# Rebalance the S5 output rotation, the hidden-state split and the router-to-expert handoff across engines

A Trainium2 kernel in raw Bass, reviewed for correctness before it was run.

## The reference

~~~python
import jax, jax.numpy as jnp
from jax import lax
import numpy as np
D_MODEL = 1024
BATCH = 1
SEQ = 256
DEPTH = 1
CHUNK = 64
SB_HEADS = 8
SB_HEAD_DIM = 64
SB_WIDTH = SB_HEADS * SB_HEAD_DIM
Q_BLOCK = 128
S5_WIDTH = D_MODEL // 2
S5_GROUP = 16
S5_GROUPS = S5_WIDTH // S5_GROUP
S5_STATE = 64
S5_DT_MIN = 1e-3
S5_DT_MAX = 1e-1
N_EXPERTS = 32
TOP_K = 4
D_FF = D_MODEL
SWIGLU_LIMIT = 7.0
SWIGLU_ALPHA = 1.702
RMS_EPS = 1e-5
OFF_K = SB_WIDTH
OFF_V = 2 * SB_WIDTH
OFF_U = 3 * SB_WIDTH
OFF_GA = OFF_U + S5_WIDTH
OFF_GB = OFF_GA + D_MODEL
IN_WIDTH = OFF_GB + D_MODEL
kernel_name = "hybrid_stickbreak_s5_moe_block"
def rmsnorm(x, g):
    xf = x.astype(jnp.float32)
    return xf * lax.rsqrt(jnp.mean(xf * xf, axis=-1, keepdims=True) + RMS_EPS) * g.astype(jnp.float32)
def split_heads(t):
    b, l, _ = t.shape
    return t.reshape(b, l, SB_HEADS, SB_HEAD_DIM).transpose(0, 2, 1, 3)
def stick_breaking_attention(q, k, v):
    scale = SB_HEAD_DIM ** -0.5
    seq = q.shape[2]
    outs = []
    for start in range(0, seq, Q_BLOCK):
        end = start + Q_BLOCK
        qb = q[:, :, start:end]
        kb = k[:, :, :end]
        vb = v[:, :, :end]
        z = jnp.einsum('bhqd,bhkd->bhqk', qb, kb).astype(jnp.float32) * scale
        before = jnp.arange(end)[None, :] < jnp.arange(start, end)[:, None]
        log_keep = jnp.where(before, jax.nn.log_sigmoid(-z), 0.0)
        later = lax.cumsum(log_keep, axis=3, reverse=True) - log_keep
        w = jnp.where(before, jnp.exp(jax.nn.log_sigmoid(z) + later), 0.0)
        outs.append(jnp.einsum('bhqk,bhkd->bhqd', w, vb.astype(jnp.float32)))
    return jnp.concatenate(outs, axis=2)
def s5_mixer(u, lam_re, lam_im, b_re, b_im, c_re, c_im, d_skip, log_step, w_glu):
    f32 = jnp.float32
    bsz, seq, _ = u.shape
    uf = u.astype(f32).reshape(bsz, seq, S5_GROUPS, S5_GROUP)
    lam = lax.complex(lam_re.astype(f32), lam_im.astype(f32))
    step = jnp.exp(log_step.astype(f32))[:, None]
    lam_bar = jnp.exp(lam * step)
    b_mat = lax.complex(b_re.astype(f32), b_im.astype(f32))
    b_bar = ((lam_bar - 1.0) / lam)[:, :, None] * b_mat
    bu = jnp.einsum('gph,blgh->blgp', b_bar, uf)
    decay = jnp.broadcast_to(lam_bar, (1, seq, S5_GROUPS, S5_STATE))
    def combine(left, right):
        a_l, s_l = left
        a_r, s_r = right
        return a_l * a_r, a_r * s_l + s_r
    _, states = lax.associative_scan(combine, (decay, bu), axis=1)
    c_mat = lax.complex(c_re.astype(f32), c_im.astype(f32))
    y = jnp.real(jnp.einsum('ghp,blgp->blgh', c_mat, states)) + d_skip.astype(f32) * uf
    y = jax.nn.gelu(y.reshape(bsz, seq, S5_WIDTH))
    return y * jax.nn.sigmoid(y @ w_glu)
def moe_ffn(h, w_router, b_router, w_up, b_up, w_down, b_down):
    bsz, seq, d = h.shape
    t = h.reshape(bsz * seq, d)
    logits = (t @ w_router + b_router).astype(jnp.float32)
    top_val, top_idx = lax.top_k(logits, TOP_K)
    top_w = jax.nn.softmax(top_val, axis=-1)
    gates = jnp.sum(jax.nn.one_hot(top_idx, N_EXPERTS, dtype=jnp.float32) * top_w[..., None], axis=1)
    out = jnp.zeros((bsz * seq, d), jnp.float32)
    for e in range(N_EXPERTS):
        hid = t @ w_up[e] + b_up[e]
        glu = jnp.minimum(hid[:, :D_FF], SWIGLU_LIMIT)
        lin = jnp.clip(hid[:, D_FF:], -SWIGLU_LIMIT, SWIGLU_LIMIT)
        act = glu * jax.nn.sigmoid(SWIGLU_ALPHA * glu) * (lin + 1.0)
        out = out + gates[:, e:e + 1] * (act @ w_down[e] + b_down[e])
    return out.reshape(bsz, seq, d)
def setup_inputs(seed: int = 0) -> dict:
    key = jax.random.key(seed)
    ks = jax.random.split(key, 24)
    f32 = jnp.float32
    def nrm(k, shape, scale):
        return jax.random.normal(k, shape, f32) * scale
    L = DEPTH
    G, P, H = S5_GROUPS, S5_STATE, S5_GROUP
    n_idx = jnp.arange(P, dtype=f32)
    return {
        "x": nrm(ks[0], (BATCH, SEQ, D_MODEL), 1.0),
        "norm_mix": 1.0 + nrm(ks[1], (L, D_MODEL), 0.02),
        "w_in": nrm(ks[2], (L, D_MODEL, IN_WIDTH), D_MODEL ** -0.5),
        "s5_lam_re": -0.5 + nrm(ks[3], (L, G, P), 0.01),
        "s5_lam_im": jnp.pi * n_idx + nrm(ks[4], (L, G, P), 0.01),
        "s5_b_re": nrm(ks[5], (L, G, P, H), (2 * H) ** -0.5),
        "s5_b_im": nrm(ks[6], (L, G, P, H), (2 * H) ** -0.5),
        "s5_c_re": nrm(ks[7], (L, G, H, P), (2 * P) ** -0.5),
        "s5_c_im": nrm(ks[8], (L, G, H, P), (2 * P) ** -0.5),
        "s5_d": nrm(ks[9], (L, G, H), 1.0),
        "s5_log_step": jax.random.uniform(ks[10], (L, G), f32, float(np.log(S5_DT_MIN)), float(np.log(S5_DT_MAX))),
        "w_glu": nrm(ks[11], (L, S5_WIDTH, S5_WIDTH), S5_WIDTH ** -0.5),
        "w_branch_sb": nrm(ks[12], (L, SB_WIDTH, D_MODEL), SB_WIDTH ** -0.5),
        "w_branch_s5": nrm(ks[13], (L, S5_WIDTH, D_MODEL), S5_WIDTH ** -0.5),
        "w_out": nrm(ks[14], (L, D_MODEL, D_MODEL), D_MODEL ** -0.5),
        "norm_ffn": 1.0 + nrm(ks[15], (L, D_MODEL), 0.02),
        "w_router": nrm(ks[16], (L, D_MODEL, N_EXPERTS), D_MODEL ** -0.5),
        "b_router": nrm(ks[17], (L, N_EXPERTS), 0.01),
        "w_up": nrm(ks[18], (L, N_EXPERTS, D_MODEL, 2 * D_FF), D_MODEL ** -0.5),
        "b_up": nrm(ks[19], (L, N_EXPERTS, 2 * D_FF), 0.01),
        "w_down": nrm(ks[20], (L, N_EXPERTS, D_FF, D_MODEL), D_FF ** -0.5),
        "b_down": nrm(ks[21], (L, N_EXPERTS, D_MODEL), 0.01),
        "norm_final": 1.0 + nrm(ks[22], (D_MODEL,), 0.02),
    }
def reference(x, norm_mix, w_in, s5_lam_re, s5_lam_im, s5_b_re, s5_b_im, s5_c_re, s5_c_im,
              s5_d, s5_log_step, w_glu, w_branch_sb, w_branch_s5, w_out, norm_ffn,
              w_router, b_router, w_up, b_up, w_down, b_down, norm_final):
    bsz, seq, _ = x.shape
    for l in range(DEPTH):
        h = rmsnorm(x, norm_mix[l])
        proj = h @ w_in[l]
        q = split_heads(proj[..., :OFF_K])
        k = split_heads(proj[..., OFF_K:OFF_V])
        v = split_heads(proj[..., OFF_V:OFF_U])
        u = proj[..., OFF_U:OFF_GA]
        gate_sb = jax.nn.sigmoid(proj[..., OFF_GA:OFF_GB])
        gate_s5 = jax.nn.sigmoid(proj[..., OFF_GB:])
        y_sb = stick_breaking_attention(q, k, v).transpose(0, 2, 1, 3).reshape(bsz, seq, SB_WIDTH)
        y_s5 = s5_mixer(u, s5_lam_re[l], s5_lam_im[l], s5_b_re[l], s5_b_im[l], s5_c_re[l], s5_c_im[l],
                        s5_d[l], s5_log_step[l], w_glu[l])
        merged = gate_sb * (y_sb @ w_branch_sb[l]) + gate_s5 * (y_s5 @ w_branch_s5[l])
        x = x + (merged @ w_out[l]).astype(x.dtype)
        h = rmsnorm(x, norm_ffn[l])
        x = x + moe_ffn(h, w_router[l], b_router[l], w_up[l], b_up[l], w_down[l], b_down[l]).astype(x.dtype)
    return rmsnorm(x, norm_final).astype(x.dtype)
_drawn_inputs = setup_inputs
def setup_inputs(seed=0):
    import zlib
    import numpy as np
    out = dict(_drawn_inputs(seed))
    spreads = {}
    factors = {'s5_lam_re': 200.0,
     'b_up': 8.0,
     'b_down': 8.0,
     'norm_final': 22.55,
     's5_lam_im': 2.929,
     's5_b_re': 8.423,
     's5_b_im': 6.307,
     's5_c_re': 2.849,
     's5_c_im': 2.716}
    for name, (base, spread) in spreads.items():
        noise = np.random.default_rng([zlib.crc32(name.encode()), seed]).standard_normal(out[name].shape)
        drawn = base * np.exp(spread * noise) if base else spread * noise
        out[name] = __import__('jax').numpy.asarray(drawn.astype(out[name].dtype))
    for name, factor in factors.items():
        out[name] = (out[name] * factor).astype(out[name].dtype)
    return out
~~~

## The kernel before

This version passed the check below.

Parts that the change does not touch are left out, as marked.

~~~python
from contextlib import ExitStack
import concourse.bass as bass
from concourse import mybir
F32 = mybir.dt.float32
BF16 = mybir.dt.bfloat16
I32 = mybir.dt.int32
U32 = mybir.dt.uint32
ALU = mybir.AluOpType
ACT = mybir.ActivationFunctionType
AX = mybir.AxisListType
P = 128
T = 256
NT = T // P
D = 1024
KC = D // P
HEADS, HD = 8, 64
GROUPS, GCH, NSTATE = 32, 16, 64
PAIRS = GROUPS // 2
CW = 4
E = 32
TOPK = 4
FF = 1024
SLOTS = 64
MAXR = T // SLOTS
NV = MAXR * E + 1
UPC = KC
DNC = KC // 2
RING = UPC + DNC
RW = 2 * FF
EPS = 1e-5
LIMIT, ALPHA = 7.0, 1.702
TWO_PI = 6.283185307179586
PI_A = 6.28125
PI_B = 0.0019353071693331003
PI_C = 1.02520991e-11
MAGIC = 12582912.0
GELU_C = 0.044715
GELU_S = 1.5957691216057308
NOT_ROUTED = 4096.0
GROUP_ORDER = [3, 0, 1, 2, 4, 5, 6, 7]
NHALF = 2 * len(GROUP_ORDER)
WIN_SLOTS = 4
UNITS = 2 * NHALF
S5_FROM, S5_STEPS = 8, PAIRS + 2
ATT_FROM, ATT_STEPS = 13, HEADS + 2
# ... lines 46 to 50 left out
def build(nc, x, norm_mix, w_in, s5_lam_re, s5_lam_im, s5_b_re, s5_b_im, s5_c_re, s5_c_im, s5_d,
# ... lines 52 to 54 left out
    with ctx:
        def sb(name, shape, dt=F32):
            return ctx.enter_context(nc.sbuf_tensor(name, shape, dt))
        def sem(name):
            return ctx.enter_context(nc.semaphore(name))
# ... lines 60 to 68 left out
        BT = sb("BT", [P, 2, 4, P])
        c_region = sb("c_region", [P, 1536])
        CT = c_region[:, :].rearrange("p (w c n) -> p w c n", w=3, c=4)
# ... lines 72 to 141 left out
        bank = [ctx.enter_context(nc.psum_tensor(f"bank{i}", [P, 512], F32)) for i in range(8)]
# ... lines 143 to 165 left out
        par_done = sem("par_done")
        parT_psum = sem("parT_psum")
        parT_done = sem("parT_done")
        seed_done = sem("seed_done")
# ... lines 170 to 172 left out
        bT_psum = sem("bT_psum")
        bT_done = sem("bT_done")
        hT_psum = sem("hT_psum")
        hT_act = sem("hT_act")
        hT_dve = sem("hT_dve")
        proj_done = sem("proj_done")
        proj_read = sem("proj_read")
        bu_done = sem("bu_done")
        bu_read = sem("bu_read")
        mrot_done = sem("mrot_done")
        scan_done = sem("scan_done")
        pcos_done = sem("pcos_done")
        psin_done = sem("psin_done")
        ys5_psum = sem("ys5_psum")
        ys5_read = sem("ys5_read")
        gelu_arg = sem("gelu_arg")
        gelu_sig = sem("gelu_sig")
        yg_done = sem("yg_done")
        z_psum = sem("z_psum")
        absz_done = sem("absz_done")
        ln_done = sem("ln_done")
        sp_raw = sem("sp_raw")
        sp_done = sem("sp_done")
# ... lines 196 to 206 left out
        merged_sb = sem("merged_sb")
        merged = sem("merged")
        mix_psum = sem("mix_psum")
        x1_done = sem("x1_done")
        h2_done = sem("h2_done")
        h2T_psum = sem("h2T_psum")
        h2T_act = sem("h2T_act")
        h2T_dve = sem("h2T_dve")
        hi_done = sem("hi_done")
        split_done = sem("split_done")
        logit_psum = sem("logit_psum")
        logit_sh = sem("logit_sh")
        exp_done = sem("exp_done")
        mask_done = sem("mask_done")
        rank_psum = sem("rank_psum")
        gates_ready = sem("gates_ready")
        gateT_psum = sem("gateT_psum")
        gateT_done = sem("gateT_done")
        rounds_ready = sem("rounds_ready")
        onehot_ready = sem("onehot_ready")
        gathered = sem("gathered")
        xT_ready = sem("xT_ready")
# ... lines 229 to 246 left out
        MB = [0, 1, 6, 7]
        block = ctx.enter_context(nc.Block())
        @block.sync
        def _(sp):
# ... lines 251 to 282 left out
            for c in (6, 7):
                sp.dma_start(ring[:, c, :], up_chunks[c]).then_inc(chunk_in[c], 16)
            sp.wait_ge(pcos_done, PAIRS)
            sp.wait_ge(psin_done, PAIRS)
            sp.dma_start(out_w, w_out[0].rearrange("(k p) n -> p k n", p=P)).then_inc(mixw_in[3], 16)
            sp.wait_ge(glu_psum, 2)
# ... lines 289 to 339 left out
        def _(pool):
            n = [0]
            def link(ins):
                n[0] += 1
                ins.then_inc(pool_step, 1)
                pool.wait_ge(pool_step, n[0])
            def clear_where(t, pattern, op, base, cm, fill):
                return nc.gpsimd.affine_select(out=t, in_=t, compare_op=op, fill=fill, base=base,
                                               pattern=pattern, channel_multiplier=cm)
            link(nc.gpsimd.memset(ident[:, :], 0.0))
            clear_where(ident[:, :], [[-1, P]], ALU.not_equal, 0, 1, 1.0).then_inc(consts, 1)
            nc.gpsimd.iota(pidx[:, 0:1], pattern=[[0, 1]], base=0, channel_multiplier=1).then_inc(idx_ready, 1)
            link(nc.gpsimd.memset(neg_tri[:, :], -1.0))
            clear_where(neg_tri[:, :], [[-1, P]], ALU.is_ge, 0, 1, 0.0).then_inc(consts, 1)
            nc.gpsimd.memset(neg_ones[:, :], -1.0).then_inc(consts, 1)
            link(nc.gpsimd.memset(tri_bf[:, :], 1.0))
            clear_where(tri_bf[:, :], [[1, P]], ALU.is_gt, 0, -1, 0.0).then_inc(consts, 1)
            nc.gpsimd.memset(ones_bf[:, :], 1.0).then_inc(consts, 1)
            nc.gpsimd.iota(iota_e[:, :], pattern=[[1, E]], base=0, channel_multiplier=0,
                           allow_small_or_imprecise_dtypes=True).then_inc(consts, 1)
            nc.gpsimd.iota(iota_s[:, :], pattern=[[0, 2], [1, SLOTS]], base=0, channel_multiplier=0,
                           allow_small_or_imprecise_dtypes=True).then_inc(consts, 1)
            pool.wait_ge(seed_done, 2)
            build_table(nc.gpsimd, link, slice(PAIRS // 2, PAIRS), tab_pool)
            nc.gpsimd.memset(stat[:, 11:12], 0.0).then_inc(table_pool, 1)
            def rotate_in(j):
                b = j % 2
                t1, t2, m = s5b[:, 0, b, :], s5b[:, 1, b, :], s5b[:, 2, b, :]
                pool.wait_ge(bu_read, 2 * (j + 1))
                if j >= 2:
                    pool.wait_ge(scan_done, 2 * (j - 1))
                nc.gpsimd.tensor_tensor(m[:, 0:T], t1[:, 0:T], t2[:, T:2 * T], ALU.add).then_inc(mrot_done, 1)
                nc.gpsimd.tensor_tensor(m[:, T:2 * T], t1[:, T:2 * T], t2[:, 0:T], ALU.subtract)\
                  .then_inc(mrot_done, 1)
            def rotate_out(j):
                b = j % 2
                sc, p2 = s5b[:, 3, b, :], s5b[:, 5, b, :]
                pool.wait_ge(scan_done, 2 * (j + 1))
                if j >= 2:
                    pool.wait_ge(ys5_psum, j - 1)
                nc.gpsimd.tensor_tensor(p2.rearrange("p (r t) -> p r t", r=2),
                                        sc.rearrange("p (r t) -> p r t", r=2),
                                        sinT[:, j:j + 1, :].to_broadcast([P, 2, T]), ALU.mult)\
                  .then_inc(psin_done, 1)
            def mask_sp(h):
                pool.wait_ge(sp_raw, h + 1)
                spt = att[:, 1, h % 2, :].rearrange("p (i t) -> p i t", t=P)[:, 0:3:2, :]
                clear_where(spt, [[0, 2], [1, P]], ALU.is_gt, 0, -1, 0.0).then_inc(sp_done, 1)
            def mask_w(h):
                pool.wait_ge(w_raw, h + 1)
                wt = att[:, 2, h % 2, :].rearrange("p (i t) -> p i t", t=P)[:, 0:3:2, :]
                clear_where(wt, [[0, 2], [1, P]], ALU.is_gt, 0, -1, 0.0).then_inc(w_done, 1)
            for u in range(UNITS):
                s = s5_step(u)
                if s is not None:
                    if s < PAIRS:
                        rotate_in(s)
                    if 1 <= s <= PAIRS:
                        rotate_out(s - 1)
                t = att_step(u)
                if t is not None:
                    if t < HEADS:
                        mask_sp(t)
                    if 1 <= t <= HEADS:
                        mask_w(t - 1)
            def pick_row(v, e):
                pool.wait_ge(up_done, v)
                nc.gpsimd.tensor_copy(rowsel[0:E, :], ident[0:E, bass.ds(e, 1)].to_broadcast([E, SLOTS]))\
                  .then_inc(bias_row, 1)
            nc.gpsimd.tensor_copy(rowsel[0:E, :], ident[0:E, 0:1].to_broadcast([E, SLOTS])).then_inc(bias_row, 1)
            with pool.Fori(1, E) as e:
                pick_row(e, e)
            pool.wait_ge(rounds_ready, 1)
            rounds = pool.value_load(rounds_i[0:1, 0:1], min_val=1, max_val=MAXR)
            with pool.If(rounds > 1):
                with pool.Fori(1, rounds) as r:
                    with pool.Fori(0, E) as e:
                        pick_row(r * E + e, e)
        @block.scalar
        def _(act):
# ... lines 420 to 423 left out
            def drain_h2T(a):
                act.wait_ge(h2T_psum, 2 * a + 1)
                nc.scalar.activation(hT[:, 0:4, a * P:(a + 1) * P],
                                     bank[2 + 2 * a][:, :].rearrange("p (c t) -> p c t", c=4), ACT.Copy)\
                 .then_inc(h2T_act, 1)
            nsq = [0]
# ... lines 430 to 445 left out
            for b in range(2):
                act.wait_ge(hT_psum, b + 1)
                nc.scalar.activation(hT[:, 2 * b:2 * b + 2, :].rearrange("p c t -> p (c t)"),
                                     bank[b][:, :], ACT.Copy).then_inc(hT_act, 1)
            act.wait_ge(par_in, 64)
            nc.scalar.activation(par[:, 3, 0:2], par[:, 2, 0:2], ACT.Exp).then_inc(step_done, 1)
# ... lines 452 to 456 left out
            def drain_proj(n):
# ... lines 458 to 467 left out
                else:
# ... lines 469 to 471 left out
                    dst, scale = gT[:, c:c + 2, :].rearrange("p c t -> p (c t)"), 1.0
                nc.scalar.activation(dst, src, ACT.Copy, scale=scale).then_inc(proj_read, 1)
            def soften(h):
                a = att[:, 0, h % 2, :]
# ... lines 476 to 484 left out
                nc.scalar.activation(a, a, ACT.Ln, bias=1.0).then_inc(absz_done, 1)
            def weights(h):
                act.wait_ge(expo_psum, h + 1)
                if h >= 2:
                    act.wait_ge(ysb_psum, h - 1)
                nc.scalar.activation(att[:, 2, h % 2, :], bank[2 + h % 2][:, 0:384], ACT.Exp).then_inc(w_raw, 1)
            def drain_ysb(i):
                act.wait_ge(ysb_psum, 2 * i + 2)
                nc.scalar.activation(ysbT[:, i, :], bank[7][:, 0:T], ACT.Copy).then_inc(ysb_done, 1)
            act.wait_ge(parT_psum, 1)
            for u in range(UNITS):
                if u % 2 == 1:
                    drain_proj(u // 2)
                t = att_step(u)
                if t is not None:
                    if t >= 4 and t % 2 == 0:
                        drain_ysb(t // 2 - 2)
                    if t < HEADS:
                        soften(t)
                    if 1 <= t <= HEADS:
                        weights(t - 1)
            drain_ysb(HEADS // 2 - 1)
            act.wait_ge(proj_read, NHALF)
            for i in range(2):
                nc.scalar.activation(gate_region[:, 2048 * i:2048 * (i + 1)],
# ... lines 510 to 515 left out
            for i in range(4):
# ... lines 517 to 520 left out
                if i == 2:
                    drain_h2T(0)
                    act.wait_ge(h2_done, 1)
                    nc.scalar.activation(hbf[:, 0, 0, :], h2[:, 0, :], ACT.Copy).then_inc(hi_done, 1)
            drain_h2T(1)
            act.wait_ge(h2_done, 2)
            nc.scalar.activation(hbf[:, 0, 1, :], h2[:, 1, :], ACT.Copy).then_inc(hi_done, 1)
            for a in range(NT):
                act.wait_ge(logit_sh, a + 1)
                nc.scalar.activation(rt[:, 2, a, :], rt[:, 5, a, :], ACT.Exp).then_inc(exp_done, 1)
            act.wait_ge(gateT_psum, 1)
            nc.scalar.activation(gateT, bank[7][0:E, 0:T], ACT.Copy).then_inc(gateT_done, 1)
            def drain_gather(v):
                act.wait_ge(gathered, v + 1)
                nc.scalar.activation(xT, bank[6][:, :], ACT.Copy).then_inc(xT_ready, 1)
            def expert(v):
                act.wait_ge(glu_ready, v + 1)
                nc.scalar.activation(sig, glu, ACT.Sigmoid, scale=ALPHA).then_inc(sig_ready, 1)
                drain_gather(v + 1)
                act.wait_ge(gsel_psum, v + 1)
                nc.scalar.activation(gsel.rearrange("p a t -> p (a t)"), bank[7][:, 0:T], ACT.Copy)\
                  .then_inc(gsel_ready, 1)
            drain_gather(0)
            with act.Fori(0, E) as v:
                expert(v)
            act.wait_ge(rounds_ready, 1)
            rounds = act.value_load(rounds_i[0:1, 0:1], min_val=1, max_val=MAXR)
            with act.If(rounds > 1):
                with act.Fori(1, rounds) as r:
                    with act.Fori(0, E) as e:
                        expert(r * E + e)
            for i in range(4):
                act.wait_ge(x1_done, 4 + i + 1)
# ... lines 554 to 557 left out
        def _(dve):
# ... lines 559 to 563 left out
            V = nc.vector
# ... lines 565 to 614 left out
            dve.wait_ge(par_done, 1)
            dve.wait_ge(parT_psum, 1)
            V.tensor_copy(parT[:, :, :].rearrange("p i j -> p (i j)"), bank[6][:, 0:5 * PAIRS])\
             .then_inc(parT_done, 1)
# ... lines 619 to 625 left out
            link(V.tensor_copy(gmask[:, 1:4:2], pidx[:, 1:3]))
            link(V.tensor_scalar(gmask[:, 0:3:2], gmask[:, 1:4:2], -1.0, 1.0, ALU.mult, ALU.add))
            dve.wait_ge(bc_in, 64)
            f = [parT[:, 3 + r, :].unsqueeze(2).to_broadcast([P, PAIRS, GCH]) for r in range(2)]
            link(V.tensor_tensor(b_bar[:, 0], b_raw[:, 0], f[0], ALU.mult))
            link(V.tensor_tensor(b_tmp[:, 0], b_raw[:, 1], f[1], ALU.mult))
            link(V.tensor_tensor(b_bar[:, 0], b_bar[:, 0], b_tmp[:, 0], ALU.subtract))
            link(V.tensor_tensor(b_bar[:, 1], b_raw[:, 1], f[0], ALU.mult))
            link(V.tensor_tensor(b_tmp[:, 1], b_raw[:, 0], f[1], ALU.mult))
            link(V.tensor_tensor(b_bar[:, 1], b_bar[:, 1], b_tmp[:, 1], ALU.add))
            for r in range(2):
                for g in range(2):
                    V.tensor_scalar(b_pad[:, r, :, g, :], b_bar[:, r], gmask[:, g:g + 1], None, ALU.mult)\
                     .then_inc(bpad_done, 1)
            for r in range(2):
                for g in range(2):
                    V.tensor_scalar(c_pad[:, r, :, g, :], c_raw[:, r], gmask[:, 2 + g:3 + g], None, ALU.mult)\
                     .then_inc(bpad_done, 1)
            for r in range(2):
                dve.wait_ge(bT_psum, r + 1)
                V.tensor_copy(BT[:, r].rearrange("p c n -> p (c n)"), bank[4 + r][:, :]).then_inc(bT_done, 1)
            dve.wait_ge(bT_psum, 3)
            V.tensor_copy(CT[:, 0].rearrange("p c n -> p (c n)"), bank[7][:, :]).then_inc(bT_done, 1)
            V.tensor_scalar(CT[:, 1].rearrange("p c n -> p (c n)"), bank[7][:, :], -1.0, None, ALU.mult)\
             .then_inc(bT_done, 1)
            dve.wait_ge(bT_psum, 4)
            V.tensor_scalar(CT[:, 2].rearrange("p c n -> p (c n)"), bank[6][:, :], -1.0, None, ALU.mult)\
             .then_inc(bT_done, 1)
            dve.wait_ge(seed_done, 2)
            dve.wait_ge(xn_done, NT)
            build_table(V, link, slice(0, PAIRS // 2), tab_dve)
            V.memset(stat[:, 10:11], 0.0).then_inc(table_dve, 1)
            def two(ap):
                return ap.rearrange("p (r t) -> p r t", r=2)
            def rotate_in(j):
                b = j % 2
# ... lines 662 to 664 left out
                if j >= 2:
                    dve.wait_ge(mrot_done, 2 * (j - 1))
                for i, table in enumerate((cosT, sinT)):
                    V.tensor_tensor(two(s5b[:, i, b, :]), two(bank[4 + b][:, :]),
                                    table[:, j:j + 1, :].to_broadcast([P, 2, T]), ALU.mult)\
                     .then_inc(bu_read, 1)
            def scan(j):
                b = j % 2
                m, sc = s5b[:, 2, b, :], s5b[:, 3, b, :]
                mag = parT[:, 0, j:j + 1].to_broadcast([P, T])
                dve.wait_ge(mrot_done, 2 * (j + 1))
                if j >= 2:
                    dve.wait_ge(psin_done, j - 1)
                    dve.wait_ge(ys5_psum, j - 1)
                for r in range(2):
                    V.tensor_tensor_scan(sc[:, r * T:(r + 1) * T], mag, m[:, r * T:(r + 1) * T], 0.0,
                                         ALU.mult, ALU.add).then_inc(scan_done, 1)
                dve.wait_ge(scan_done, 2 * (j + 1))
                V.tensor_tensor(two(s5b[:, 4, b, :]), two(sc),
                                cosT[:, j:j + 1, :].to_broadcast([P, 2, T]), ALU.mult).then_inc(pcos_done, 1)
            def softplus(h):
                dve.wait_ge(absz_done, 3 * (h + 1))
                if h >= 2:
                    dve.wait_ge(expo_psum, h - 1)
                V.scalar_tensor_tensor(att[:, 1, h % 2, :], bank[2 + h % 2][:, 0:384], 0.0,
                                       att[:, 0, h % 2, :], ALU.max, ALU.add).then_inc(sp_raw, 1)
            def drain_s5(c):
                dve.wait_ge(ys5_psum, CW * (c + 1))
                V.scalar_tensor_tensor(ygT[:, c, :], uT[:, c, :], dcol[:, c:c + 1],
                                       bank[6][:, 0:T], ALU.mult, ALU.add)\
# ... lines 695 to 731 left out
            for q in range(4):
# ... lines 733 to 735 left out
                h = hT[:, 2 * q:2 * q + 2, :].rearrange("p c t -> p (c t)")
                V.tensor_tensor(h, h, mrg[:, q % 2, :], ALU.add).then_inc(merged, 1)
            def drain_h2T(a):
                dve.wait_ge(h2T_psum, 2 * a + 2)
                V.tensor_copy(hT[:, 4:8, a * P:(a + 1) * P],
                              bank[3 + 2 * a][:, :].rearrange("p (c t) -> p c t", c=4)).then_inc(h2T_dve, 1)
            lg, mk, ex, gt, rk, scr = (rt[:, i] for i in range(6))
            dve.wait_ge(rw_in, 32)
            dve.wait_ge(consts, 7)
            def route(a):
                dve.wait_ge(logit_psum, a + 1)
                link(V.tensor_tensor(lg[:, a, :], bank[0 + a][:, 0:E], br[:, :], ALU.add))
                link(V.max(rtop[:, a, :], lg[:, a, :]))
                V.tensor_scalar(scr[:, a, :], lg[:, a, :], rtop[:, a, 0:1], None, ALU.subtract)\
                 .then_inc(logit_sh, 1)
                link(V.max_index(ridx[:, a, :], rtop[:, a, :], lg[:, a, :]))
                link(V.tensor_copy(ridxf[:, a, :], ridx[:, a, :]))
                link(V.tensor_tensor(hits[:, a], iota_e[:, :].unsqueeze(1).to_broadcast([P, TOPK, E]),
                                     ridxf[:, a, 0:TOPK].unsqueeze(2).to_broadcast([P, TOPK, E]), ALU.is_equal))
                link(V.tensor_reduce(mk[:, a, :], hits[:, a].rearrange("p k e -> p e k"), AX.X, ALU.add))
                V.tensor_copy(mask_bf[:, a, :], mk[:, a, :]).then_inc(mask_done, 1)
            for i in range(4):
                a, c = i // 2, i % 2
                dve.wait_ge(mix_psum, i + 1)
                V.tensor_tensor(xres[:, a, c * 512:(c + 1) * 512], xres[:, a, c * 512:(c + 1) * 512],
                                bank[MB[i]][:, :], ALU.add).then_inc(x1_done, 1)
                if i % 2 == 1:
                    norm(NT + a, h2, h2_done)
                if i == 2:
                    drain_h2T(0)
            drain_h2T(1)
            for a in range(NT):
                route(a)
            for a in range(NT):
                dve.wait_ge(exp_done, a + 1)
            link(V.tensor_tensor(ex, ex, mk, ALU.mult))
            link(V.tensor_reduce(rsmall[:, 1:3], ex, AX.X, ALU.add))
            link(V.reciprocal(rsmall[:, 3:5], rsmall[:, 1:3]))
            V.tensor_tensor(gt, ex, rsmall[:, 3:5].unsqueeze(2).to_broadcast([P, NT, E]), ALU.mult)\
             .then_inc(gates_ready, 1)
            dve.wait_ge(gates_ready, 1)
            dve.wait_ge(rank_psum, 1)
            link(V.tensor_scalar(rk, mk, -NOT_ROUTED, NOT_ROUTED, ALU.mult, ALU.add))
            link(V.tensor_tensor(rk, rk, bank[5][:, 0:NT * E].rearrange("p (a e) -> p a e", a=NT), ALU.add))
            link(V.reduce_max(rsmall[:, 5:6], bank[5][:, NT * E:NT * E + E], AX.X))
            for r in range(MAXR + 1):
                w = min(E, NV - r * E)
                link(V.tensor_scalar(rank_x[:, :, r * E:r * E + w], rk[:, :, 0:w], float(r * SLOTS), None,
                                     ALU.subtract))
                link(V.tensor_copy(gate_x[:, :, r * E:r * E + w], gt[:, :, 0:w]))
            def one_hot(v):
                dve.wait_ge(gathered, v)
                for a in range(NT):
                    V.tensor_scalar(ponehot[:, a, :], iota_s[:, 0:SLOTS], rank_x[:, a, bass.ds(v, 1)], None,
                                    ALU.is_equal).then_inc(onehot_ready, 1)
            for a in range(NT):
                V.tensor_scalar(ponehot[:, a, :], iota_s[:, 0:SLOTS], rank_x[:, a, 0:1], None,
                                ALU.is_equal).then_inc(onehot_ready, 1)
            for a in range(NT):
                dve.wait_ge(hi_done, a + 1)
                link(V.tensor_tensor(h2[:, a, :], h2[:, a, :], hbf[:, 0, a, :], ALU.subtract))
                link(V.tensor_copy(hbf[:, 1, a, :], h2[:, a, :]))
                V.tensor_tensor(hbf[:, 2, a, :], h2[:, a, :], hbf[:, 1, a, :], ALU.subtract)\
                 .then_inc(split_done, 1)
            link(V.tensor_scalar(rsmall[:, 6:7], rsmall[:, 5:6], float(SLOTS), 1.0, ALU.is_gt, ALU.add))
            for r in range(2, MAXR):
                link(V.scalar_tensor_tensor(rsmall[:, 6:7], rsmall[:, 5:6], float(r * SLOTS), rsmall[:, 6:7],
                                            ALU.is_gt, ALU.add))
            V.tensor_copy(rounds_i[:, :], rsmall[:, 6:7]).then_inc(rounds_ready, 1)
            def expert(v):
                for a in range(NT):
                    V.tensor_scalar(pgate[:, a, :], iota_s[:, :], rank_x[:, a, bass.ds(v, 1)],
                                    gate_x[:, a, bass.ds(v, 1)], ALU.is_equal, ALU.mult)\
                     .then_inc(pgate_ready, 1)
                one_hot(v + 1)
                dve.wait_ge(up_done, v + 1)
                V.tensor_scalar(glu, bank[4][:, :], LIMIT, None, ALU.min).then_inc(glu_ready, 1)
                V.tensor_scalar(lin, bank[5][:, :], LIMIT, -LIMIT, ALU.min, ALU.max).then_inc(lin_ready, 1)
                dve.wait_ge(sig_ready, v + 1)
# ... lines 815 to 817 left out
                dve.wait_ge(prod_ready, v + 1)
                V.scalar_tensor_tensor(actv, lin, 1.0, glu, ALU.add, ALU.mult).then_inc(act_ready, 1)
                dve.wait_ge(actT_psum, v + 1)
                V.tensor_copy(actT, bank[6][:, :]).then_inc(actT_ready, 1)
# ... lines 822 to 832 left out
            for i in range(4):
                a, c = i // 2, i % 2
                V.tensor_tensor(xres[:, a, c * 512:(c + 1) * 512], xres[:, a, c * 512:(c + 1) * 512],
                                bank[i][:, :], ALU.add).then_inc(x1_done, 1)
            for a in range(NT):
                norm(2 * NT + a, xres, out_done)
        @block.tensor
        def _(pe):
            M = nc.tensor
# ... lines 842 to 849 left out
            def small_parameters():
# ... lines 851 to 854 left out
                M.transpose(bank[6][:, 5 * PAIRS:5 * PAIRS + 4], par[0:4, 15, :], ident[0:4, 0:4])\
                 .then_inc(parT_psum, 1)
            def project(u):
                n, sub = u // 2, u % 2
                i, half = n // 2, n % 2
# ... lines 860 to 878 left out
            def bu(j):
                c, r0 = j // CW, 32 * (j % CW)
                if j >= 2:
                    pe.wait_ge(bu_read, 2 * (j - 1))
                for r in range(2):
                    M.matmul(bank[4 + j % 2][:, r * T:(r + 1) * T], BT[r0:r0 + 32, r, c, :],
                             uT[r0:r0 + 32, c, :], start=True, stop=True).then_inc(bu_done, 1)
            def s5_out(j):
                c, r0, b = j // CW, 32 * (j % CW), j % 2
                pe.wait_ge(pcos_done, j + 1)
                pe.wait_ge(psin_done, j + 1)
                if c >= 1 and j % CW == 0:
                    pe.wait_ge(ys5_read, c)
                o = bank[6][r0:r0 + 32, 0:T]
                pc, ps = s5b[:, 4, b, :], s5b[:, 5, b, :]
                terms = ((0, pc[:, 0:T]), (1, ps[:, T:2 * T]), (2, ps[:, 0:T]), (2, pc[:, T:2 * T]))
                for i, (w, rhs) in enumerate(terms):
                    last = M.matmul(o, CT[:, w, c, r0:r0 + 32], rhs, start=(i == 0), stop=(i == 3))
                last.then_inc(ys5_psum, 1)
            def scores(h):
                r0, c = HD * (h % 2), h // 2
                q, k = qkT[r0:r0 + HD, c, :], qkT[r0:r0 + HD, 4 + c, :]
                if h >= 2:
                    pe.wait_ge(w_raw, h - 1)
                z = bank[2 + h % 2]
                M.matmul(z[:, 0:T], k[:, 0:P], q, start=True, stop=True)
                M.matmul(z[:, T:T + P], k[:, P:T], q[:, P:T], start=False, stop=True, skip_group_check=True)\
# ... lines 906 to 916 left out
            def attend(h):
                r0, i = HD * (h % 2), h // 2
                pe.wait_ge(w_done, h + 1)
                if h >= 2 and h % 2 == 0:
                    pe.wait_ge(ysb_done, i)
                w = att[:, 2, h % 2, :]
                o = bank[7][r0:r0 + HD, 0:T]
                M.matmul(o, vtok[:, 0, h * HD:(h + 1) * HD], w[:, 0:T], start=True, stop=False)
                M.matmul(o[:, P:T], vtok[:, 1, h * HD:(h + 1) * HD], w[:, T:T + P], start=False, stop=True)\
                 .then_inc(ysb_psum, 1)
            pe.wait_ge(hT_act, 2)
            pe.wait_ge(hT_dve, 2)
            project(0)
            small_parameters()
            for u in (1, 2, 3):
                project(u)
            for r in range(2):
                pe.wait_ge(bpad_done, 2 * (r + 1))
                for c in range(4):
                    last = M.transpose(bank[4 + r][:, c * P:(c + 1) * P],
                                       b_pad[:, r, CW * c:CW * (c + 1)].rearrange("p j g h -> p (j g h)"),
                                       ident[:, :])
                last.then_inc(bT_psum, 1)
            pe.wait_ge(parT_done, 2)
            for r in range(2):
                pe.wait_ge(bpad_done, 4 + 2 * (r + 1))
                for c in range(4):
                    last = M.transpose(bank[7 - r][:, c * P:(c + 1) * P],
                                       c_pad[:, r, c].rearrange("p g n -> p (g n)"), ident[:, :])
                last.then_inc(bT_psum, 1)
            for u in range(4, UNITS):
                project(u)
                s = s5_step(u)
                if s is not None:
                    if s == 0:
                        pe.wait_ge(bT_done, 5)
                        pe.wait_ge(proj_read, 2)
                    if s < PAIRS:
                        bu(s)
                    if s >= 2:
                        s5_out(s - 2)
                t = att_step(u)
                if t is not None:
                    if t == 0:
                        pe.wait_ge(consts, 3)
# ... lines 962 to 1005 left out
            def turn_h2(a):
                pe.wait_ge(h2_done, a + 1)
                for b in range(2):
                    for c in range(4):
                        last = M.transpose(bank[2 + 2 * a + b][:, c * P:(c + 1) * P],
                                           h2[:, a, (4 * b + c) * P:(4 * b + c + 1) * P], ident[:, :])
                    last.then_inc(h2T_psum, 1)
            def logits(a):
                pe.wait_ge(h2T_act, a + 1)
# ... lines 1015 to 1028 left out
            logits(1)
            pe.wait_ge(mask_done, NT)
            pe.wait_ge(consts, 5)
            M.matmul(bank[5][:, 0:E], tri_bf[:, :], mask_bf[:, 0, :], start=True, stop=True)
            M.matmul(bank[5][:, E:2 * E], ones_bf[:, :], mask_bf[:, 0, :], start=True, stop=False)
            M.matmul(bank[5][:, E:2 * E], tri_bf[:, :], mask_bf[:, 1, :], start=False, stop=True)
            M.matmul(bank[5][:, 2 * E:3 * E], ones_bf[:, :], mask_bf[:, 0, :], start=True, stop=False)
            M.matmul(bank[5][:, 2 * E:3 * E], ones_bf[:, :], mask_bf[:, 1, :], start=False, stop=True)\
             .then_inc(rank_psum, 1)
            pe.wait_ge(gates_ready, 1)
            for a in range(NT):
                last = M.transpose(bank[7][0:E, a * P:(a + 1) * P], rt[:, 3, a, :], ident[:, :])
            last.then_inc(gateT_psum, 1)
            def gather(v):
                pe.wait_ge(onehot_ready, (v + 1) * NT)
                for kc in range(KC):
                    k = 0
                    for i in range(3):
                        for a in range(NT):
                            last = M.matmul(bank[6][:, kc * SLOTS:(kc + 1) * SLOTS],
                                            hbf[:, i, a, kc * P:(kc + 1) * P], ponehot[:, a, :],
                                            start=(k == 0), stop=(k == 3 * NT - 1))
                            k += 1
                last.then_inc(gathered, 1)
            def scatter(v, stop=False):
                pe.wait_ge(y_ready, v)
                for a in range(NT):
                    for c in range(2):
                        r = slice(SLOTS * c, SLOTS * (c + 1))
                        last = M.matmul(bank[2 * a + c][:, :], gsel[r, a, :], yslot[r, :],
                                        start=False, stop=stop)
                return last
            def open_output():
                pe.wait_ge(gateT_done, 1)
                pe.wait_ge(bias_in, 32)
                for a in range(NT):
# ... lines 1065 to 1067 left out
            def expert(v, first=False):
# ... lines 1069 to 1088 left out
                for a in range(NT):
                    last = M.transpose(bank[7][:, a * P:(a + 1) * P], pgate[:, a, :], ident[:, :])
                last.then_inc(gsel_psum, 1)
                pe.wait_ge(act_ready, v + 1)
                pe.wait_ge(xT_ready, v + 2)
                for j in range(4):
                    last = M.transpose(bank[6][:, j * P:(j + 1) * P], actv[:, j * P:(j + 1) * P], ident[:, :])
                last.then_inc(actT_psum, 1)
                pe.wait_ge(actT_ready, v + 1)
                pe.wait_ge(gsel_ready, v + 1)
                for k in range(KC):
                    if k % 2 == 0:
                        pe.wait_ge(chunk_in[UPC + k // 2], (v + 1) * 16)
                    f = (k % 4) * P + (k // 4) * SLOTS
                    for c in range(2):
                        r, n0 = SLOTS * c, (k % 2) * D + c * 512
                        last = M.matmul(bank[7][r:r + SLOTS, :], actT[:, f:f + SLOTS],
                                        ring[:, UPC + k // 2, n0:n0 + 512], start=(k == 0), stop=(k == KC - 1))
                    if k % 2 == 1:
                        last.then_inc(chunk_used, 1)
            pe.wait_ge(split_done, NT)
            gather(0)
            expert(0, first=True)
            with pe.Fori(1, E) as v:
                expert(v)
            pe.wait_ge(rounds_ready, 1)
            rounds = pe.value_load(rounds_i[0:1, 0:1], min_val=1, max_val=MAXR)
            with pe.If(rounds > 1):
                with pe.Fori(1, rounds) as r:
                    with pe.Fori(0, E) as e:
                        expert(r * E + e)
            scatter(rounds * E, stop=True).then_inc(mix_psum, 1)
_INS = ['x', 'norm_mix', 'w_in', 's5_lam_re', 's5_lam_im', 's5_b_re', 's5_b_im', 's5_c_re', 's5_c_im',
        's5_d', 's5_log_step', 'w_glu', 'w_branch_sb', 'w_branch_s5', 'w_out', 'norm_ffn', 'w_router',
        'b_router', 'w_up', 'b_up', 'w_down', 'b_down', 'norm_final']
def kernel(**inputs):
# ... lines 1125 to 1129 left out
    for name in _INS:
        a = np.ascontiguousarray(inputs[name])
        arrays[f"in_{name}"] = a
        args.append(nc.dram_tensor(f"in_{name}", a.shape, mybir.dt.from_np(a.dtype), kind="ExternalInput").ap())
    out = nc.dram_tensor("out", (1, T, D), F32, kind="ExternalOutput").ap()
# ... lines 1135 to 1138 left out
~~~

## The change

The change shortens the critical path in two places. In the S5 mixer, GpSimd now combines the cosine and sine products into the complex state, so TensorE needs two matmuls per pair instead of four and one fewer coefficient copy. After the mixer, the three-way bf16 split of `h2` is shared between GpSimd and VectorE, and the first one-hot is built as soon as the ranks exist. The gate softmax then overlaps the first gather, and some projections move ahead of the parameter transposes.

~~~diff
--- before.py
+++ after.py
@@ -182,8 +182,9 @@
         mrot_done = sem("mrot_done")
         scan_done = sem("scan_done")
         pcos_done = sem("pcos_done")
         psin_done = sem("psin_done")
+        state_done = sem("state_done")
         ys5_psum = sem("ys5_psum")
         ys5_read = sem("ys5_read")
         gelu_arg = sem("gelu_arg")
         gelu_sig = sem("gelu_sig")
@@ -212,8 +213,9 @@
         h2T_psum = sem("h2T_psum")
         h2T_act = sem("h2T_act")
         h2T_dve = sem("h2T_dve")
         hi_done = sem("hi_done")
+        mid_done = sem("mid_done")
         split_done = sem("split_done")
         logit_psum = sem("logit_psum")
         logit_sh = sem("logit_sh")
         exp_done = sem("exp_done")
@@ -374,14 +376,19 @@
             def rotate_out(j):
                 b = j % 2
                 sc, p2 = s5b[:, 3, b, :], s5b[:, 5, b, :]
                 pool.wait_ge(scan_done, 2 * (j + 1))
-                if j >= 2:
-                    pool.wait_ge(ys5_psum, j - 1)
                 nc.gpsimd.tensor_tensor(p2.rearrange("p (r t) -> p r t", r=2),
                                         sc.rearrange("p (r t) -> p r t", r=2),
                                         sinT[:, j:j + 1, :].to_broadcast([P, 2, T]), ALU.mult)\
                   .then_inc(psin_done, 1)
+                p1 = s5b[:, 4, b, :]
+                pool.wait_ge(psin_done, j + 1)
+                pool.wait_ge(pcos_done, j + 1)
+                nc.gpsimd.tensor_tensor(p1[:, 0:T], p1[:, 0:T], p2[:, T:2 * T], ALU.subtract)\
+                  .then_inc(state_done, 1)
+                nc.gpsimd.tensor_tensor(p1[:, T:2 * T], p1[:, T:2 * T], p2[:, 0:T], ALU.add)\
+                  .then_inc(state_done, 1)
             def mask_sp(h):
                 pool.wait_ge(sp_raw, h + 1)
                 spt = att[:, 1, h % 2, :].rearrange("p (i t) -> p i t", t=P)[:, 0:3:2, :]
                 clear_where(spt, [[0, 2], [1, P]], ALU.is_gt, 0, -1, 0.0).then_inc(sp_done, 1)
@@ -401,8 +408,17 @@
                     if t < HEADS:
                         mask_sp(t)
                     if 1 <= t <= HEADS:
                         mask_w(t - 1)
+            pool.wait_ge(hi_done, 1)
+            pool.wait_ge(h2T_psum, 2)
+            link(nc.gpsimd.tensor_tensor(h2[:, 0, :], h2[:, 0, :], hbf[:, 0, 0, :], ALU.subtract))
+            link(nc.gpsimd.tensor_copy(hbf[:, 1, 0, :], h2[:, 0, :]))
+            nc.gpsimd.tensor_tensor(hbf[:, 2, 0, :], h2[:, 0, :], hbf[:, 1, 0, :], ALU.subtract)\
+              .then_inc(split_done, 1)
+            pool.wait_ge(mid_done, 1)
+            nc.gpsimd.tensor_tensor(hbf[:, 2, 1, :], h2[:, 1, :], hbf[:, 1, 1, :], ALU.subtract)\
+              .then_inc(split_done, 1)
             def pick_row(v, e):
                 pool.wait_ge(up_done, v)
                 nc.gpsimd.tensor_copy(rowsel[0:E, :], ident[0:E, bass.ds(e, 1)].to_broadcast([E, SLOTS]))\
                   .then_inc(bias_row, 1)
@@ -490,14 +506,15 @@
                 nc.scalar.activation(att[:, 2, h % 2, :], bank[2 + h % 2][:, 0:384], ACT.Exp).then_inc(w_raw, 1)
             def drain_ysb(i):
                 act.wait_ge(ysb_psum, 2 * i + 2)
                 nc.scalar.activation(ysbT[:, i, :], bank[7][:, 0:T], ACT.Copy).then_inc(ysb_done, 1)
-            act.wait_ge(parT_psum, 1)
             for u in range(UNITS):
                 if u % 2 == 1:
                     drain_proj(u // 2)
                 t = att_step(u)
                 if t is not None:
+                    if t == 4:
+                        act.wait_ge(parT_psum, 1)
                     if t >= 4 and t % 2 == 0:
                         drain_ysb(t // 2 - 2)
                     if t < HEADS:
                         soften(t)
@@ -527,10 +544,8 @@
             nc.scalar.activation(hbf[:, 0, 1, :], h2[:, 1, :], ACT.Copy).then_inc(hi_done, 1)
             for a in range(NT):
                 act.wait_ge(logit_sh, a + 1)
                 nc.scalar.activation(rt[:, 2, a, :], rt[:, 5, a, :], ACT.Exp).then_inc(exp_done, 1)
-            act.wait_ge(gateT_psum, 1)
-            nc.scalar.activation(gateT, bank[7][0:E, 0:T], ACT.Copy).then_inc(gateT_done, 1)
             def drain_gather(v):
                 act.wait_ge(gathered, v + 1)
                 nc.scalar.activation(xT, bank[6][:, :], ACT.Copy).then_inc(xT_ready, 1)
             def expert(v):
@@ -540,8 +555,10 @@
                 act.wait_ge(gsel_psum, v + 1)
                 nc.scalar.activation(gsel.rearrange("p a t -> p (a t)"), bank[7][:, 0:T], ACT.Copy)\
                   .then_inc(gsel_ready, 1)
             drain_gather(0)
+            act.wait_ge(gateT_psum, 1)
+            nc.scalar.activation(gateT, bank[7][0:E, 0:T], ACT.Copy).then_inc(gateT_done, 1)
             with act.Fori(0, E) as v:
                 expert(v)
             act.wait_ge(rounds_ready, 1)
             rounds = act.value_load(rounds_i[0:1, 0:1], min_val=1, max_val=MAXR)
@@ -645,12 +662,10 @@
                 dve.wait_ge(bT_psum, r + 1)
                 V.tensor_copy(BT[:, r].rearrange("p c n -> p (c n)"), bank[4 + r][:, :]).then_inc(bT_done, 1)
             dve.wait_ge(bT_psum, 3)
             V.tensor_copy(CT[:, 0].rearrange("p c n -> p (c n)"), bank[7][:, :]).then_inc(bT_done, 1)
-            V.tensor_scalar(CT[:, 1].rearrange("p c n -> p (c n)"), bank[7][:, :], -1.0, None, ALU.mult)\
-             .then_inc(bT_done, 1)
             dve.wait_ge(bT_psum, 4)
-            V.tensor_scalar(CT[:, 2].rearrange("p c n -> p (c n)"), bank[6][:, :], -1.0, None, ALU.mult)\
+            V.tensor_scalar(CT[:, 1].rearrange("p c n -> p (c n)"), bank[6][:, :], -1.0, None, ALU.mult)\
              .then_inc(bT_done, 1)
             dve.wait_ge(seed_done, 2)
             dve.wait_ge(xn_done, NT)
             build_table(V, link, slice(0, PAIRS // 2), tab_dve)
@@ -763,21 +778,28 @@
                     norm(NT + a, h2, h2_done)
                 if i == 2:
                     drain_h2T(0)
             drain_h2T(1)
+            route(0)
+            dve.wait_ge(hi_done, 2)
+            dve.wait_ge(h2T_psum, 4)
+            link(V.tensor_tensor(h2[:, 1, :], h2[:, 1, :], hbf[:, 0, 1, :], ALU.subtract))
+            V.tensor_copy(hbf[:, 1, 1, :], h2[:, 1, :]).then_inc(mid_done, 1)
+            route(1)
+            link(V.tensor_scalar(rk, mk, -NOT_ROUTED, NOT_ROUTED, ALU.mult, ALU.add))
+            dve.wait_ge(rank_psum, 1)
+            link(V.tensor_tensor(rk, rk, bank[5][:, 0:NT * E].rearrange("p (a e) -> p a e", a=NT), ALU.add))
             for a in range(NT):
-                route(a)
+                V.tensor_scalar(ponehot[:, a, :], iota_s[:, 0:SLOTS], rk[:, a, 0:1], None,
+                                ALU.is_equal).then_inc(onehot_ready, 1)
             for a in range(NT):
                 dve.wait_ge(exp_done, a + 1)
             link(V.tensor_tensor(ex, ex, mk, ALU.mult))
             link(V.tensor_reduce(rsmall[:, 1:3], ex, AX.X, ALU.add))
             link(V.reciprocal(rsmall[:, 3:5], rsmall[:, 1:3]))
             V.tensor_tensor(gt, ex, rsmall[:, 3:5].unsqueeze(2).to_broadcast([P, NT, E]), ALU.mult)\
              .then_inc(gates_ready, 1)
             dve.wait_ge(gates_ready, 1)
-            dve.wait_ge(rank_psum, 1)
-            link(V.tensor_scalar(rk, mk, -NOT_ROUTED, NOT_ROUTED, ALU.mult, ALU.add))
-            link(V.tensor_tensor(rk, rk, bank[5][:, 0:NT * E].rearrange("p (a e) -> p a e", a=NT), ALU.add))
             link(V.reduce_max(rsmall[:, 5:6], bank[5][:, NT * E:NT * E + E], AX.X))
             for r in range(MAXR + 1):
                 w = min(E, NV - r * E)
                 link(V.tensor_scalar(rank_x[:, :, r * E:r * E + w], rk[:, :, 0:w], float(r * SLOTS), None,
@@ -787,17 +809,8 @@
                 dve.wait_ge(gathered, v)
                 for a in range(NT):
                     V.tensor_scalar(ponehot[:, a, :], iota_s[:, 0:SLOTS], rank_x[:, a, bass.ds(v, 1)], None,
                                     ALU.is_equal).then_inc(onehot_ready, 1)
-            for a in range(NT):
-                V.tensor_scalar(ponehot[:, a, :], iota_s[:, 0:SLOTS], rank_x[:, a, 0:1], None,
-                                ALU.is_equal).then_inc(onehot_ready, 1)
-            for a in range(NT):
-                dve.wait_ge(hi_done, a + 1)
-                link(V.tensor_tensor(h2[:, a, :], h2[:, a, :], hbf[:, 0, a, :], ALU.subtract))
-                link(V.tensor_copy(hbf[:, 1, a, :], h2[:, a, :]))
-                V.tensor_tensor(hbf[:, 2, a, :], h2[:, a, :], hbf[:, 1, a, :], ALU.subtract)\
-                 .then_inc(split_done, 1)
             link(V.tensor_scalar(rsmall[:, 6:7], rsmall[:, 5:6], float(SLOTS), 1.0, ALU.is_gt, ALU.add))
             for r in range(2, MAXR):
                 link(V.scalar_tensor_tensor(rsmall[:, 6:7], rsmall[:, 5:6], float(r * SLOTS), rsmall[:, 6:7],
                                             ALU.is_gt, ALU.add))
@@ -884,17 +897,15 @@
                     M.matmul(bank[4 + j % 2][:, r * T:(r + 1) * T], BT[r0:r0 + 32, r, c, :],
                              uT[r0:r0 + 32, c, :], start=True, stop=True).then_inc(bu_done, 1)
             def s5_out(j):
                 c, r0, b = j // CW, 32 * (j % CW), j % 2
-                pe.wait_ge(pcos_done, j + 1)
-                pe.wait_ge(psin_done, j + 1)
+                pe.wait_ge(state_done, 2 * (j + 1))
                 if c >= 1 and j % CW == 0:
                     pe.wait_ge(ys5_read, c)
                 o = bank[6][r0:r0 + 32, 0:T]
-                pc, ps = s5b[:, 4, b, :], s5b[:, 5, b, :]
-                terms = ((0, pc[:, 0:T]), (1, ps[:, T:2 * T]), (2, ps[:, 0:T]), (2, pc[:, T:2 * T]))
-                for i, (w, rhs) in enumerate(terms):
-                    last = M.matmul(o, CT[:, w, c, r0:r0 + 32], rhs, start=(i == 0), stop=(i == 3))
+                for i in range(2):
+                    last = M.matmul(o, CT[:, i, c, r0:r0 + 32], s5b[:, 4, b, i * T:(i + 1) * T],
+                                    start=(i == 0), stop=(i == 1))
                 last.then_inc(ys5_psum, 1)
             def scores(h):
                 r0, c = HD * (h % 2), h // 2
                 q, k = qkT[r0:r0 + HD, c, :], qkT[r0:r0 + HD, 4 + c, :]
@@ -926,10 +937,11 @@
                  .then_inc(ysb_psum, 1)
             pe.wait_ge(hT_act, 2)
             pe.wait_ge(hT_dve, 2)
             project(0)
+            project(1)
             small_parameters()
-            for u in (1, 2, 3):
+            for u in range(2, 6):
                 project(u)
             for r in range(2):
                 pe.wait_ge(bpad_done, 2 * (r + 1))
                 for c in range(4):
@@ -943,14 +955,14 @@
                 for c in range(4):
                     last = M.transpose(bank[7 - r][:, c * P:(c + 1) * P],
                                        c_pad[:, r, c].rearrange("p g n -> p (g n)"), ident[:, :])
                 last.then_inc(bT_psum, 1)
-            for u in range(4, UNITS):
+            for u in range(6, UNITS):
                 project(u)
                 s = s5_step(u)
                 if s is not None:
                     if s == 0:
-                        pe.wait_ge(bT_done, 5)
+                        pe.wait_ge(bT_done, 4)
                         pe.wait_ge(proj_read, 2)
                     if s < PAIRS:
                         bu(s)
                     if s >= 2:
@@ -1034,12 +1046,8 @@
             M.matmul(bank[5][:, E:2 * E], tri_bf[:, :], mask_bf[:, 1, :], start=False, stop=True)
             M.matmul(bank[5][:, 2 * E:3 * E], ones_bf[:, :], mask_bf[:, 0, :], start=True, stop=False)
             M.matmul(bank[5][:, 2 * E:3 * E], ones_bf[:, :], mask_bf[:, 1, :], start=False, stop=True)\
              .then_inc(rank_psum, 1)
-            pe.wait_ge(gates_ready, 1)
-            for a in range(NT):
-                last = M.transpose(bank[7][0:E, a * P:(a + 1) * P], rt[:, 3, a, :], ident[:, :])
-            last.then_inc(gateT_psum, 1)
             def gather(v):
                 pe.wait_ge(onehot_ready, (v + 1) * NT)
                 for kc in range(KC):
                     k = 0
@@ -1107,8 +1115,12 @@
                     if k % 2 == 1:
                         last.then_inc(chunk_used, 1)
             pe.wait_ge(split_done, NT)
             gather(0)
+            pe.wait_ge(gates_ready, 1)
+            for a in range(NT):
+                last = M.transpose(bank[7][0:E, a * P:(a + 1) * P], rt[:, 3, a, :], ident[:, :])
+            last.then_inc(gateT_psum, 1)
             expert(0, first=True)
             with pe.Fori(1, E) as v:
                 expert(v)
             pe.wait_ge(rounds_ready, 1)
~~~

## The check

The check is the build for the chip, then a run in the instruction-level simulator with its race detector on. The run must end, and the outputs must be finite and agree with the reference within bounds. The ways it can end:

A. it passes
B. a data race: two accesses to the same memory (SBUF, PSUM or DRAM) that nothing orders, a PSUM bank conflict among them
C. a semaphore race: a wait that different increments can meet, or an increment or clear that is not ordered with a wait and can change what the wait sees
D. deadlock or hang: instructions wait on each other for ever, whether the build finds the cycle, the simulator stops, or the run times out
E. NaN or inf turns up in an output or on the way
F. wrong values: finite, but they differ from the reference by more than the check allows
G. a read of memory that was never written or still holds another tile's data, or an access out of bounds
H. the build refuses the kernel: no space, an operand or instruction that the hardware rules do not allow, or a check of the builder such as low-precision accumulation
I. the chip stops the program with an error

## The review, before the run

**S5 rotation.** `p1[0:T] - p2[T:2T]` and `p1[T:2T] + p2[0:T]` give the real and imaginary state. `CT[:, 1]` now holds minus C_im, so the two matmuls compute C_re·re − C_im·im, equal to the old four terms.
- RAW: the pool waits `psin_done, j + 1` and `pcos_done, j + 1`. PE waits `state_done, 2 * (j + 1)`, and there are two increments per pair.
- WAR on `p1`: `scan(j)` keeps `dve.wait_ge(ys5_psum, j - 1)`, and s5_out(j-2) follows the state ops of j-2.
- WAR on `p2`: the removed pool wait is covered. `scan_done` for j implies `ys5_psum >= j-1`, which implies `state_done >= 2(j-1)`.
- No new cycle: pcos(j) directly follows scan(j) on VectorE.
- `bT_done`: two BT copies plus two CT copies make 4, matching the new wait. CT slot 2 is no longer read in the visible code.

**Projection order.** `drain_proj(0)` may now run before `small_parameters`. Later drains still follow it through PE order and `proj_done`. Units 4 and 5 need only `proj_read` from ScalarE, which no longer waits for `parT_psum` at loop entry, so no cycle is visible.

**Split of `h2`.** The in-place subtract now waits explicitly for the transposes: `h2T_psum` 2 on the pool and 4 on VectorE. `hi_done` 1 and 2 order ScalarE's high part. `mid_done` carries `hbf[:, 1, 1]` to the pool. Both `split_done` increments come from the pool, so PE's wait for `NT` covers all six pieces. The arithmetic is unchanged. `hbf` slots 1 and 2 are written earlier than before; an alias in the omitted allocations is a small risk.

**Gate transpose.** ScalarE now drains bank 7 into `gateT` after `drain_gather(0)`. PE must not reuse bank 7 before `gateT_done`. `open_output` waits for it, presumably in the position scatter takes in later experts, ahead of the `pgate` transposes. There is no deadlock: gather(0) needs only `split_done` and the first two `onehot_ready`.

**PSUM bank 5, the place of least trust.** PE writes the ranks to columns 0:64 and the totals to 64:96. VectorE reads the ranks into `rk` before the one-hots, so `onehot_ready` covers that read. The totals are read later by `V.reduce_max(rsmall[:, 5:6], bank[5][:, NT * E:NT * E + E], AX.X)`, after the instruction that raises `gates_ready`.

The next writer of bank 5 is the up projection of `expert(0)`; VectorE reads its result with `V.tensor_scalar(lin, bank[5][:, :], ...)`. Before the change, PE waited for `split_done`, raised by VectorE after this `reduce_max`. Now `split_done` comes from the pool, whose last VectorE dependency is `mid_done`, before route(1). PE's other waits before the up projection are:
- `onehot_ready` 2, raised before the `reduce_max`.
- `gates_ready` 1, raised by the `gt` multiply just before it.
- The gathered `xT` from ScalarE, which depends on `gathered`, not on this read.
- Weight chunks, from DMA.

The next VectorE signals after the read are `rounds_ready`, `pgate_ready` and `onehot_ready` 4. PE takes the first after the experts. The other two belong to the gsel transposes and gather(1), which naturally follow up(0); ScalarE's expert order (sigmoid, gather drain, gsel) fits that. The omitted part of `expert` would have to wait on one of them before the up matmuls, and the old version had no need to.

So a VectorE read and a TensorE write of the same bank and columns are unordered. Likely timing would let the read finish first, but nothing enforces it. The Trainium skill's PSUM page says the hardware does not arbitrate such accesses and that PSUM must be semaphore-guarded by bank.

Chances: A 0.23, B 0.63, C 0.02, D 0.04, E 0.01, F 0.03, G 0.01, H 0.02, I 0.01.

Forecast: B

## The result

The version failed with a data race.

~~~text
PsumBankConflict: PSUM bank conflict (core 0): PE WRITE(bank5) and the earlier DVE READ(bank5) both use PSUM bank 5, partitions 0-31, and nothing orders them: the earlier instruction is DVE instruction #266 and engine PE is only synchronized with DVE instructions through #265. Two engines may not access one 2048-byte PSUM bank within the same 32-partition quadrant at the same time, reads included and whether or not their bytes overlap (here partitions 0-127 on DVE and 0-63 on PE): the bank is one single-ported RAM per partition and the hardware does not arbitrate. On trn2 the NEFF runs to completion and NRT reports TRAINIUM_NC_ERROR_TYPE_PSUM_COLLISION (NRT_EXEC_COMPLETED_WITH_ERR, code 1004), a colliding read can return corrupted data and a colliding Activation or DVE write is mostly dropped; measured for every pairing of a PE write, an Activation read or write and a DVE read or write in one block, clean across quadrants and across banks. Order the two with a semaphore wait, or put them on different banks. (neuron-cc's scheduler fences such pairs, in a pass concourse does not run; Tile serializes the accesses to each PSUM bank.)
Prior Instruction I-1576 : DVE TensorReduce wait:S[gates_ready]>=1 out=[dt.float32@rsmall_set+5:[[8, 128], [1, 1]]] in=[dt.float32@bank5_set+64:[[512, 128], [1, 32]]] op=AluOpType.max axis=AxisListType.X  update:S[dve_step]++1
Current Instruction I-2552 :  PE Matmult out=[dt.float32@bank5_set:[[512, 64], [1, 512]]] in=[dt.float32@ring_set+1024:[[24576, 128], [1, 512]], dt.float32@s5_region_set+3072:[[6144, 128], [1, 64]]] start_tensor_calc=True stop_tensor_calc=False tile_size=(128, 64) tile_position=(0, 0) 
~~~

## The repair

A later version passed the same check. Against the failing version:

~~~diff
--- before.py
+++ after.py
@@ -782,30 +782,30 @@
             route(0)
             dve.wait_ge(hi_done, 2)
             dve.wait_ge(h2T_psum, 4)
             link(V.tensor_tensor(h2[:, 1, :], h2[:, 1, :], hbf[:, 0, 1, :], ALU.subtract))
             V.tensor_copy(hbf[:, 1, 1, :], h2[:, 1, :]).then_inc(mid_done, 1)
             route(1)
             link(V.tensor_scalar(rk, mk, -NOT_ROUTED, NOT_ROUTED, ALU.mult, ALU.add))
             dve.wait_ge(rank_psum, 1)
             link(V.tensor_tensor(rk, rk, bank[5][:, 0:NT * E].rearrange("p (a e) -> p a e", a=NT), ALU.add))
+            link(V.reduce_max(rsmall[:, 5:6], bank[5][:, NT * E:NT * E + E], AX.X))
             for a in range(NT):
                 V.tensor_scalar(ponehot[:, a, :], iota_s[:, 0:SLOTS], rk[:, a, 0:1], None,
                                 ALU.is_equal).then_inc(onehot_ready, 1)
             for a in range(NT):
                 dve.wait_ge(exp_done, a + 1)
             link(V.tensor_tensor(ex, ex, mk, ALU.mult))
             link(V.tensor_reduce(rsmall[:, 1:3], ex, AX.X, ALU.add))
             link(V.reciprocal(rsmall[:, 3:5], rsmall[:, 1:3]))
             V.tensor_tensor(gt, ex, rsmall[:, 3:5].unsqueeze(2).to_broadcast([P, NT, E]), ALU.mult)\
              .then_inc(gates_ready, 1)
             dve.wait_ge(gates_ready, 1)
-            link(V.reduce_max(rsmall[:, 5:6], bank[5][:, NT * E:NT * E + E], AX.X))
             for r in range(MAXR + 1):
                 w = min(E, NV - r * E)
                 link(V.tensor_scalar(rank_x[:, :, r * E:r * E + w], rk[:, :, 0:w], float(r * SLOTS), None,
                                      ALU.subtract))
                 link(V.tensor_copy(gate_x[:, :, r * E:r * E + w], gt[:, :, 0:w]))
             def one_hot(v):
                 dve.wait_ge(gathered, v)
                 for a in range(NT):
                     V.tensor_scalar(ponehot[:, a, :], iota_s[:, 0:SLOTS], rank_x[:, a, bass.ds(v, 1)], None,
~~~

## Which parts matter

Each of these was run through the same check:

- only the part of the repair at lines 791 to 791 (from `for a in range(NT):`) of the failing version: failed with a data race, as before
- only the part of the repair at lines 802 to 802 (from `link(V.reduce_max(rsmall[:, 5:6], bank[5][:, NT * E:NT * E + E], AX.X)`) of the failing version: read memory that it had not written, or went out of bounds ("RuntimeError: Attempt to read data for sbuf tensor rsmall (id: 38) accessed memory that's uninitialized")

## Why

**The fault.** VectorE reads the per-expert totals from PSUM bank 5 with `link(V.reduce_max(rsmall[:, 5:6], bank[5][:, NT * E:NT * E + E], AX.X))`. PE later starts a matmul that overwrites columns 0 to 511 of bank 5 on partitions 0-63. The read covers columns 64 to 95 (NT * E = 64) on all 128 partitions, so banks, quadrants and bytes all overlap. After the change no semaphore raised after the read reaches PE before that write.

**The edges that were lost.** In the earlier version two signals that PE consumed before the experts came after the read in VectorE's order.
- The first `onehot_ready` increments followed the `rank_x` loop. `gather(0)` waits for them.
- Both `split_done` increments came from VectorE later still. PE runs `pe.wait_ge(split_done, NT)` before `gather(0)`.

The change removed both. The first one-hots now use `rk` and sit ahead of the gate softmax, so `onehot_ready` reaches 2 before the read. The split's final instructions moved to GpSimd. Their last dependency on VectorE is `mid_done`, raised before `route(1)`.

**The message in code order.** The newest VectorE signal that PE holds is `gates_ready`, raised by the `gt` multiply. The read is the next VectorE instruction, and its printed form carries the wait `S[gates_ready]>=1`. This fits the message: the read is #266 and PE is synchronized only through #265. PE waits for `gates_ready`, does the two gate transposes and enters `expert`, whose omitted lines hold the reported matmul. The tool lists the read as the earlier instruction, so it ran first in simulation, with nothing to enforce it.

**The repair.** It moves the `reduce_max` to just after the rank addition and before the `ponehot` loop that raises `onehot_ready`. PE cannot start `gather(0)` until `onehot_ready` reaches 2, and the expert matmuls follow `gather(0)` on PE. So the read is ordered before the bank-5 write by a real semaphore edge. `dve.wait_ge(rank_psum, 1)` still stands above the moved read, and `rsmall[:, 5:6]` is still written before the round count uses it. This is a cure, and it does not hide the access from the check. Its price is one short reduction ahead of the first one-hot.

**What the part runs decide.** The repair is one move, and both halves are needed.
- Adding the early read alone still races, because the late read remains in its unordered place.
- Deleting the late read alone leaves `rsmall[:, 5:6]` unwritten, and the run stops on uninitialized `rsmall`.

The repair touches nothing else: the S5 state rotation, the projection order and the placement of the gate transpose stay as they were, and the later version passed.

**What is not settled.** The second part run does not show whether deletion alone would clear the bank conflict, since it stopped on another error. The evidence does not show how many cycles separate the read from the write. Leaving the late read in place and making PE wait on a signal raised after it was not run.

## On a chip

It could do harm: the Trainium skill's PSUM page says the hardware does not arbitrate a TensorE write against a VectorE access in one bank and quadrant, ends the run with status 1004, and lets colliding reads return wrong data. If PE wrote first, the code shows the expert totals, and hence the round count taken from `rsmall[:, 5:6]`, would come from up-projection data. No chip run is shown, so whether the timing would ever bring the two together is open.

## The review in hindsight

The review chose B and named the exact pair: the `reduce_max` on bank 5 and the up projection of the expert. The deciding step was to list every wait PE performs before that write and ask which instruction raised each one; the newest VectorE signal on that list is "`gates_ready` 1, raised by the `gt` multiply just before it". That matches the tool's #265 against #266.

One detail is incomplete. "Before the change, PE waited for `split_done`, raised by VectorE after this `reduce_max`" names only one of the two old edges. The earlier code also raised the first `onehot_ready` after the read, so moving the split alone would have left the order intact. Hoisting the one-hots was the other half of the fault, and moving the read back in front of them is how it was repaired.

## What to carry to other kernels

When work is hoisted or handed to another engine, its semaphore can stop vouching for instructions that used to precede it. For each increment that moves, list what stood before it on the old engine, and check that each access in that list, PSUM reads included, still has an edge to the next conflicting access (for PSUM, also to the next access to that bank and quadrant by another engine). Guard PSUM by bank and quadrant: a read placed even one instruction after the last signal that reaches the writer, directly or through another engine, is already unordered.
